# A change to a kernel

A Trainium2 kernel in Tile for eight cores. Each change is traced through the code before it is run; then its result is given, and at the end why.

## The inputs

From the reference program:

~~~python
D_MODEL = 1024
BATCH = 1
SEQ = 256
DEPTH = 2
CHUNK = 64
Q_BLOCK = 128
HEAD_DIM = 64
FOX_HEADS = 8
FOX_DIM = FOX_HEADS * HEAD_DIM
GLA_HEADS = 4
GLA_DK = 64
GLA_DV = 128
GLA_QK = GLA_HEADS * GLA_DK
GLA_V = GLA_HEADS * GLA_DV
GLA_RANK = 16
GLA_TAU = 16.0
MIX_WIDTH = FOX_DIM + GLA_V
IN_COLS = 3 * FOX_DIM + FOX_HEADS + 2 * GLA_QK + 2 * GLA_V + GLA_RANK
S5_GROUP = 16
S5_GROUPS = D_MODEL // S5_GROUP
S5_STATE = 64
D_FF = 2816
N_EXPERTS = 8
TOP_K = 2
EXPERT_FF = 2816
N_EVEN = (DEPTH + 1) // 2
N_ODD = DEPTH // 2
EPS = 1e-6
kernel_name = "fox_gla_s5_moe_adaln_hybrid"
~~~

The reference program's inputs, by name, type and shape, before any split over the cores:

~~~text
x: bfloat16 [1, 256, 1024]
c: bfloat16 [1, 1024]
e_norm_mix: bfloat16 [1, 1024]
e_mod_mix_w: bfloat16 [1, 1024, 3072]
e_mod_mix_b: bfloat16 [1, 3072]
e_w_in: bfloat16 [1, 1024, 3096]
e_fox_fb: bfloat16 [1, 8]
e_gla_w2: bfloat16 [1, 16, 256]
e_gla_b2: bfloat16 [1, 256]
e_gla_norm: bfloat16 [1, 128]
e_w_o: bfloat16 [1, 1024, 1024]
e_norm_ffn: bfloat16 [1, 1024]
e_mod_ffn_w: bfloat16 [1, 1024, 3072]
e_mod_ffn_b: bfloat16 [1, 3072]
e_ffn_gate: bfloat16 [1, 1024, 2816]
e_ffn_up: bfloat16 [1, 1024, 2816]
e_ffn_down: bfloat16 [1, 2816, 1024]
o_norm_mix: bfloat16 [1, 1024]
o_mod_mix_w: bfloat16 [1, 1024, 3072]
o_mod_mix_b: bfloat16 [1, 3072]
o_w_in: bfloat16 [1, 1024, 1024]
o_lam_re: bfloat16 [1, 64, 64]
o_lam_im: bfloat16 [1, 64, 64]
o_log_dt: bfloat16 [1, 64]
o_b_re: bfloat16 [1, 64, 64, 16]
o_b_im: bfloat16 [1, 64, 64, 16]
o_c_re: bfloat16 [1, 64, 16, 64]
o_c_im: bfloat16 [1, 64, 16, 64]
o_d_skip: bfloat16 [1, 1024]
o_w_glu: bfloat16 [1, 1024, 1024]
o_w_o: bfloat16 [1, 1024, 1024]
o_norm_ffn: bfloat16 [1, 1024]
o_mod_ffn_w: bfloat16 [1, 1024, 3072]
o_mod_ffn_b: bfloat16 [1, 3072]
o_router: bfloat16 [1, 1024, 8]
o_exp_gate: bfloat16 [1, 8, 1024, 2816]
o_exp_up: bfloat16 [1, 8, 1024, 2816]
o_exp_down: bfloat16 [1, 8, 2816, 1024]
final_norm: bfloat16 [1024]
~~~

## The kernel

This version passes the check below. Parts that the changes do not touch are left out, as marked.

~~~python
import math
import numpy as np
import concourse.bass as bass
from concourse import mybir
ALL = ("core_a", "core_b", "hbm")
GROUPS = [list(range(8))]
EPS = 1e-6
L = 8
NCH = 32
def input_shard_spec():
    col = (None, ALL)
    return {
        "e_norm_mix": col, "e_norm_ffn": col, "o_norm_mix": col, "o_norm_ffn": col,
        "o_d_skip": col, "final_norm": (ALL,),
        "e_w_o": (None, None, ALL), "o_w_in": (None, None, ALL),
        "o_w_glu": (None, None, ALL), "o_w_o": (None, None, ALL),
        "e_ffn_gate": (None, None, ALL), "e_ffn_up": (None, None, ALL),
        "e_ffn_down": (None, ALL, None),
        "e_fox_fb": col,
        "o_lam_re": (None, ALL, None), "o_lam_im": (None, ALL, None), "o_log_dt": col,
        "o_b_re": (None, ALL, None, None), "o_b_im": (None, ALL, None, None),
        "o_c_re": (None, ALL, None, None), "o_c_im": (None, ALL, None, None),
# ... lines 23 to 26 left out
def kernel(tc, ins, outs):
# ... lines 28 to 30 left out
    A = mybir.ActivationFunctionType
    O = mybir.AluOpType
    X = mybir.AxisListType
    V, S, G, T, SP = nc.vector, nc.scalar, nc.gpsimd, nc.tensor, nc.sync
    uid = [0]
    def nm(p="t"):
        uid[0] += 1
        return f"{p}{uid[0]}"
    pid = SP.partition_id()
    import contextlib
    with contextlib.ExitStack() as stack:
# ... lines 42 to 48 left out
        def open_pool(name, side="left", bufs=1):
            st = contextlib.ExitStack()
            pools[name] = (st, st.enter_context(tc.sbuf_pool(name=name, bufs=bufs, side=side, reuse_waits="tile")))
            return pools[name][1]
        def close_pool(name):
            pools[name][0].close()
        phase = [None]
        def C(shape, d=f32, n="c"):
            x = nm(n)
            return cp.tile(shape, d, name=x, tag=x)
        def W(shape, d=f32, tag=None):
            x = nm("w")
            return phase[0].tile(shape, d, name=x, tag=tag or x)
        def PS(tag, d=f32, cols=512):
            return psp.tile([128, cols], d, name=nm("ps"), tag=tag)
        def mm(out, lhsT, rhs, start, stop):
            return T.matmul(out, lhsT=lhsT, rhs=rhs, start=start, stop=stop, skip_group_check=True)
        def table(name):
            S.preload_act_table_set(name)
        act = S.activation
        def raw(t):
            return t[:].bitcast(dt.uint16) if t.dtype == f16 else t[:]
        def broadcast(pairs):
            with tc.collective(replica_groups=GROUPS, shared_outs=[d[:] for d, _ in pairs], sems=len(pairs)) as cc:
                ns = [cc.remote_dma_broadcast_einops(raw(d), raw(s_), remote_sem=cc.sems[i],
                                                     repeat="R p f -> S p R f")
                      for i, (d, s_) in enumerate(pairs)]
                for i, (d, _) in enumerate(pairs):
                    cc.wait_inc(cc.sems[i], ns[i], acquire=[d[:]])
        WL = 264
        def exchange(mh, ml):
            hh = rxp.tile([128, 8, mh.shape[1]], f16, name=nm("hh"), tag="rxh")
            hl = rxp.tile([128, 8, ml.shape[1]], f16, name=nm("hl"), tag="rxl")
            broadcast([(hh, mh), (hl, ml)])
            return hh, hl
        def alltoall(src, dst):
            with tc.collective(replica_groups=GROUPS, shared_outs=[dst[:]], sems=1) as cc:
                n = cc.remote_dma_broadcast_einops(dst[:], src[:], remote_sem=cc.sems[0],
                                                   rearrange="R P S F -> S P R F")
                cc.wait_inc(cc.sems[0], n, acquire=[dst[:]])
# ... lines 89 to 92 left out
        def P(pool, shape, d=f32):
            x = nm("p")
            return pool.tile(shape, d, name=x, tag=x)
        def Q5(shape, d=f32, tag=None):
            x = nm("q")
            return (pools["ffn"][1] if "ffn" in pools else ffnw).tile(shape, d, name=x, tag=tag or x)
        def S5(shape, d=f32, tag=None):
            x = nm("s")
            return s5p.tile(shape, d, name=x, tag=tag or x)
        table("natural_log_exp_and_others")
        win = ins["e_w_in"][0]
        def load_mod_w(name):
            w = mwp.tile([128, 8, 3, 128], bf16, name=nm("mw"), tag="mw")
            b = C([128, 3], bf16)
            h = (w, b, name)
            for s in range(2):
                load_mod_slice(h, s)
            SP.dma_start(out=b[:], in_=ins[name + "_b"][0].rearrange("(s n) -> n s", s=3)[bass.ds(pid * 128, 128), :])
            return h
        def load_mod_slice(h, s):
            w, _, name = h
            SP.dma_start(out=w[:, :, s, :], in_=ins[name + "_w"][0, :, bass.ds(pid * 128 + s * 1024, 128)]
                         .rearrange("(k p) n -> p k n", p=128))
        def vec(name):
            v = C([128, 1], bf16)
            ap = ins[name][:] if name == "final_norm" else ins[name][0]
            SP.dma_start(out=v[:], in_=ap.unsqueeze(1))
            return v
        def load_win(dst, off, n):
            SP.dma_start(out=dst, in_=win[:, bass.ds(off, n)].rearrange("(k p) n -> p k n", p=128))
        def load_sq(dst, name):
            SP.dma_start(out=dst[:], in_=ins[name][0].rearrange("(k p) n -> p k n", p=128))
        def hold(dst, after):
            V.tensor_copy(out=dst, in_=after)
        ccol = C([128, 8], bf16)
        SP.dma_start(out=ccol[:], in_=ins["c"][0].rearrange("(k p) -> p k", p=128))
        xs = C([128, 2, 128], bf16)
        xfull = W([128, 2, 1024], bf16)
        SP.dma_start(out=xfull[:], in_=ins["x"][0].rearrange("(i p) d -> p i d", p=128))
        SP.dma_start(out=xs[:], in_=ins["x"][0, :, bass.ds(pid * 128, 128)].rearrange("(i p) d -> p i d", p=128))
        mw_mix = load_mod_w("e_mod_mix")
        nw_mix = vec("e_norm_mix")
# ... lines 135 to 139 left out
        V.memset(wC[:], 0.0)
        SP.dma_start(out=wC[:, :, 0:16], in_=win[:, 3080:3096].rearrange("(k p) n -> p k n", p=128))
        load_win(wC[:, :, 32:33], pid + 1536, 1)
        load_win(wC[:, :, 64:128], pid * 64 + 2568, 64)
        load_win(wA[:, :, 0:64], pid * 64, 64)
        load_win(wA[:, :, 64:128], hp * 64 + 1544, 64)
        w2 = C([16, 64], bf16)
        SP.dma_start(out=w2[:], in_=ins["e_gla_w2"][0, :, bass.ds(hp * 64, 64)])
        b2 = C([128, 1], bf16)
        SP.dma_start(out=b2[64:128, :], in_=ins["e_gla_b2"][0, bass.ds(hp * 64, 64)].unsqueeze(1))
        fb = C([128, 1], bf16)
        SP.dma_start(out=fb[32:33, :], in_=ins["e_fox_fb"][:, :])
        ones = C([128, 128])
        V.memset(ones[:], 1.0)
        epsc = C([128, 1])
        V.memset(epsc[:], EPS)
        nhalf = C([128, 2])
        V.memset(nhalf[:], -0.5)
# ... lines 158 to 160 left out
        BA = Q5([128, 2, L, 4, 32], f16)
        CA = S5([128, 2, 4, L + 1, 32], f16)
        BB = Q5([128, 2, 4, 32], f16)
        KT = S5([128, L, 128], f16)
# ... lines 165 to 174 left out
        V.tensor_copy(out=c32[:], in_=ccol[:])
        ce = W([128, 8])
        V.tensor_scalar(out=ce[:], in0=c32[:], scalar1=-80.0, scalar2=None, op0=O.max)
        act(out=ce[:], in_=ce[:], func=A.Exp, scale=-1.0)
        V.tensor_scalar_add(ce[:], ce[:], 1.0)
        V.reciprocal(ce[:], ce[:])
# ... lines 181 to 183 left out
        V.tensor_copy(out=sc16[:, :, 0], in_=sc32[:])
        V.tensor_tensor(out=sc16[:, :, 1], in0=sc32[:], in1=sc16[:, :, 0], op=O.subtract)
        def mods_mm(h):
            w, b, _ = h
            p = PS("m")
            for s in range(2):
                for k in range(8):
                    mm(p[:, 2 * s:2 * s + 2], w[:, k, s, :], sc16[:, k, :], k == 0, k == 7)
            return p
        def mods_fin(h, p, normw):
            _, b, _ = h
            b1 = C([128, 1])
            V.tensor_scalar(out=b1[:], in0=b[:, 1:2], scalar1=1.0, scalar2=None, op0=O.add)
            t = C([128, 2])
            V.tensor_reduce(out=t[:], in_=p[:, 0:4].rearrange("p (s h) -> p s h", h=2), axis=X.X, op=O.add)
            a = C([128, 1])
            V.scalar_tensor_tensor(out=a[:], in0=t[:, 1:2], scalar=b1[:], in1=normw[:], op0=O.add, op1=O.mult)
            m = C([128, 1])
            V.tensor_tensor(out=m[:], in0=t[:, 0:1], in1=b[:, 0:1], op=O.add)
            return m, a
        def gate_mm(h):
            w, b, _ = h
            p = PS("m")
            for k in range(8):
                mm(p[:, 0:2], w[:, k, 2, :], sc16[:, k, :], k == 0, k == 7)
            return p
        def gate_fin(h, p):
            m = C([128, 1])
            V.tensor_reduce(out=m[:], in_=p[:, 0:2], axis=X.X, op=O.add)
            V.tensor_tensor(out=m[:], in0=m[:], in1=h[1][:, 2:3], op=O.add)
            return m
        def hilo2(mh, ml, src, scale=None):
            if scale is None:
                S.copy(out=mh[:], in_=src)
                V.tensor_tensor(out=ml[:, 0:256], in0=src, in1=mh[:], op=O.subtract)
            else:
                act(out=mh[:], in_=src, func=A.Copy, scale=scale)
                V.scalar_tensor_tensor(out=ml[:, 0:256], in0=src, scalar=scale, in1=mh[:], op0=O.mult,
                                       op1=O.subtract)
        def rstd_of(out, ss, n):
            act(out=out, in_=ss, func=A.Ln, scale=1.0 / n, bias=epsc[64:128, :])
            act(out=out, in_=out, func=A.Exp, scale=-0.5)
        def rstd_small(out, ss, n):
            V.tensor_scalar(out=out, in0=ss, scalar1=1.0 / n, scalar2=EPS, op0=O.mult, op1=O.add)
            G.tensor_tensor(out=out, in0=out, in1=nhalf[:], op=O.pow)
        wz = C([128, 512], bf16)
        V.memset(wz[:], 0.0)
        def warm(n, tag="m"):
            p = PS(tag) if n else None
            for _ in range(n):
                mm(p[:], wz[:, 0:128], wz[:], True, True)
        sq = W([128, 1024], bf16)
        ssx = W([128, 2])
        sq2 = W([128, 1024], bf16)
        act(out=sq[:], in_=xfull[:, 0, :], func=A.Square, accum_out=ssx[:, 0:1])
        V.scalar_tensor_tensor(out=sq2[:], in0=xfull[:, 1, :], scalar=1.0, in1=xfull[:, 1, :],
                               op0=O.mult, op1=O.mult, accum_out=ssx[:, 1:2])
        rx0 = W([128, 2])
        rstd_small(rx0[:], ssx[:], 1024.0)
        identb = C([128, 128], bf16)
        V.tensor_copy(out=identb[:], in_=ident[:])
        xn = W([128, 2, 128])
        for i in range(2):
            V.tensor_scalar(out=xn[:, i, :], in0=xs[:, i, :], scalar1=rx0[:, i:i + 1], scalar2=None, op0=O.mult)
        pt = PS("g")
        for i in range(2):
            T.transpose(pt[:, i * 128:(i + 1) * 128], xn[:, i, :], ident[:])
        ptx = PS("u", bf16, 1024)
        for i in range(2):
            T.transpose(ptx[:, i * 128:(i + 1) * 128], xs[:, i, :], identb[:])
        m_mix, a_mix = mods_fin(mw_mix, mods_mm(mw_mix), nw_mix)
        mh1, ml1 = W([128, 256], f16), W([128, 256], f16)
        act(out=mh1[:], in_=pt[:, 0:256], func=A.Identity, scale=a_mix[:], bias=m_mix[:])
        h32 = W([128, 256])
        V.tensor_scalar(out=h32[:], in0=pt[:, 0:256], scalar1=a_mix[:], scalar2=m_mix[:], op0=O.mult, op1=O.add)
        V.tensor_tensor(out=ml1[:], in0=h32[:], in1=mh1[:], op=O.subtract)
        warm(8)
        h1 = exchange(mh1, ml1)
        mneg = C([128, 128], bf16)
        G.affine_select(out=mneg[:], in_=zeros[:], pattern=[[-1, 128]], compare_op=O.is_ge, fill=-1e30,
                        base=0, channel_multiplier=1)
        G.affine_select(out=mc[:], in_=mc[:], pattern=[[1, 256]], compare_op=O.is_ge, fill=0.0,
                        base=0, channel_multiplier=-1)
        iota = C([128, 128])
        G.iota(iota[:], pattern=[[1, 128]], base=0, channel_multiplier=0,
               allow_small_or_imprecise_dtypes=True)
        trib = C([128, 128], bf16)
        G.affine_select(out=trib[:], in_=ones[:], pattern=[[1, 128]], compare_op=O.is_gt, fill=0.0,
                        base=0, channel_multiplier=-1)
        hold(wB[0:1, 0, 64:65], ml1[0:1, 0:1])
        lreb, limb, ldtb = C([128, 4], bf16), C([128, 4], bf16), C([128, 4], bf16)
        def load_two(dst, src):
            for two in range(2):
                SP.dma_start(out=dst[two * 64:two * 64 + 64], in_=src[two])
        load_win(wB[:, :, 64:128], hp * 64 + 1800, 64)
        load_win(wB[:, :, 0:64], pid * 64 + 512, 64)
        load_two(ldtb, [ins["o_log_dt"][0].rearrange("(gp two) -> two gp", two=2)[i].partition_broadcast(64)
                        for i in range(2)])
        load_win(wV[:, :, 64:128], pid * 64 + 2056 + 64 - (pid % 2) * 128, 64)
        load_two(lreb, ins["o_lam_re"][0].rearrange("(gp two) s -> two s gp", two=2))
        load_win(wV[:, :, 128:192], pid * 64 + 2056, 64)
        load_two(limb, ins["o_lam_im"][0].rearrange("(gp two) s -> two s gp", two=2))
        load_win(wV[:, :, 0:64], pid * 64 + 1024, 64)
        gn = C([128, 1], bf16)
        SP.dma_start(out=gn[64:128, :], in_=ins["e_gla_norm"][0, bass.ds((pid % 2) * 64, 64)].unsqueeze(1))
        mw_ffn = load_mod_w("e_mod_ffn")
        nw_ffn = vec("e_norm_ffn")
        br, bi = C([128, 4, 16], bf16), C([128, 4, 16], bf16)
        cnat = C([128, 2, 64], bf16)
        wo = C([128, 8, 128], bf16)
        SP.dma_start(out=wo[0:64, :, :], in_=ins["e_w_o"][0, 0:512, :].rearrange("(k p) n -> p k n", p=64))
        load_two(br, ins["o_b_re"][0].rearrange("(gp two) s k -> two s gp k", two=2))
        SP.dma_start(out=wo[64:128, :, :], in_=ins["e_w_o"][0, 512:1024, :].rearrange("(k p) n -> p k n", p=64))
        load_two(bi, ins["o_b_im"][0].rearrange("(gp two) s k -> two s gp k", two=2))
        load_mod_slice(mw_mix, 2)
        SP.dma_start(out=cnat[:, 0, :], in_=ins["o_c_re"][0].rearrange("g k s -> (g k) s"))
        SP.dma_start(out=cnat[:, 1, :], in_=ins["o_c_im"][0].rearrange("g k s -> (g k) s"))
        mw_s5 = load_mod_w("o_mod_mix")
        nw_s5 = vec("o_norm_mix")
        wg = P(ffnw, [128, 8, 384], bf16)
        wu = P(ffnw, [128, 8, 384], bf16)
        V.memset(wg[:, :, 352:384], 0.0)
        V.memset(wu[:, :, 352:384], 0.0)
        xT = C([128, 256])
        V.tensor_copy(out=xT[:], in_=ptx[:, 0:256])
        identh = C([128, 128], f16)
        V.tensor_copy(out=identh[:], in_=ident[:])
# ... lines 311 to 316 left out
        BAT = S5([128, 2 * L, 128], f16)
        def shift_cols(ml, m):
            V.tensor_copy(out=ml[:, 256:257], in_=m[:, 0:1])
            V.tensor_tensor(out=ml[:, 257:258], in0=m[:, 0:1], in1=ml[:, 256:257], op=O.subtract)
        def proj(p, wt, rows, h, n=256):
            for i in range(2):
                for k in range(8):
                    mm(p[0:rows, 0:n], wt[:, k, 0:rows], h[i][:, k, 0:n], i == 0 and k == 0, i == 1 and k == 7)
        pA, pB, pC = PS("g"), PS("u"), PS("y")
        proj(pC, wC, 128, h1)
        glr = W([16, 2, 256], f16)
        S.copy(out=glr[:, 0, :], in_=pC[0:16, 0:256])
        V.tensor_tensor(out=glr[:, 1, :], in0=pC[0:16, 0:256], in1=glr[:, 0, :], op=O.subtract)
        pL = PS("m")
        for i in range(2):
            for k in range(8):
                mm(pA[:, 0:256], wA[:, k, :], h1[i][:, k, 0:256], i == 0 and k == 0, i == 1 and k == 7)
            if i == 0:
                for h in range(2):
# ... lines 336 to 340 left out
        V.tensor_scalar(out=gc[g6, :], in0=pC[g6, 0:256], scalar1=-80.0, scalar2=None, op0=O.max)
        act(out=lat[g6, :], in_=pL[g6, 0:256], func=A.Abs, bias=b2[g6, :])
        act(out=lat[g6, :], in_=lat[g6, :], func=A.Exp, scale=-1.0)
        V.tensor_scalar(out=la[g6, :], in0=pL[g6, 0:256], scalar1=b2[g6, :], scalar2=0.0, op0=O.add, op1=O.min)
        act(out=lat[g6, :], in_=lat[g6, :], func=A.Ln, bias=1.0)
        cum = W([128, 256])
        bcum = W([128, 256])
        V.tensor_tensor(out=la[g6, :], in0=la[g6, :], in1=lat[g6, :], op=O.subtract)
        act(out=lt[f1, :], in_=pC[f1, 0:256], func=A.Abs, bias=fb[f1, :])
        V.tensor_tensor_scan(out=bcum[g6, :], data0=onesr[g6, :], data1=la[g6, :], initial=0.0,
                             op0=O.mult, op1=O.add)
        act(out=lt[f1, :], in_=lt[f1, :], func=A.Exp, scale=-1.0)
        act(out=lt[f1, :], in_=lt[f1, :], func=A.Ln, bias=1.0)
        NK = 4 * (L + 1)
        NB = 4 * NCH
# ... lines 356 to 363 left out
        G.tensor_add(den[:], den[:], dn2[:])
        act(out=dts[:], in_=ldtb[:], func=A.Exp)
        TWO_PI_HI, TWO_PI_LO, MAGIC = 6.28125, 2 * math.pi - 6.28125, 12582912.0
        def reduce_angle(t, n):
            qf_ = Q5([128, n])
            G.tensor_scalar(out=qf_[:], in0=t, scalar1=1.0 / (2 * math.pi), scalar2=MAGIC, op0=O.mult, op1=O.add)
            G.tensor_scalar(out=qf_[:], in0=qf_[:], scalar1=-MAGIC, scalar2=None, op0=O.add)
            qh = Q5([128, n])
            for c in (-TWO_PI_HI, -TWO_PI_LO):
                G.tensor_scalar(out=qh[:], in0=qf_[:], scalar1=c, scalar2=None, op0=O.mult)
                G.tensor_add(t, t, qh[:])
            G.tensor_scalar(out=t, in0=t, scalar1=3.1415925, scalar2=-3.1415925, op0=O.min, op1=O.max)
# ... lines 376 to 395 left out
        V.tensor_scalar(out=nref[g6, 0:3], in0=bcum[g6, 63:192:64], scalar1=-T16, scalar2=None, op0=O.mult)
        V.tensor_scalar(out=pref[g6, 0:3], in0=bcum[g6, 63:192:64], scalar1=T16, scalar2=None, op0=O.mult)
        V.tensor_scalar(out=lf[f1, :], in0=pC[f1, 0:256], scalar1=fb[f1, :], scalar2=0.0, op0=O.add, op1=O.min)
        eq, ek = W([128, 384]), W([128, 384])
        for j, c in enumerate((0, 2)):
            b = slice(j * 128, (j + 1) * 128)
            act(out=eq[g6, b], in_=bcum[g6, b], func=A.Exp, scale=T16, bias=nref[g6, c:c + 1])
            act(out=ek[g6, b], in_=bcum[g6, b], func=A.Exp, scale=-T16, bias=pref[g6, c:c + 1])
        act(out=eq[g6, 256:384], in_=bcum[g6, 128:256], func=A.Exp, scale=T16, bias=nref[g6, 1:2])
        act(out=ek[g6, 256:384], in_=bcum[g6, 0:128], func=A.Exp, scale=-T16, bias=pref[g6, 1:2])
        qg, kg = W([128, 384]), W([128, 384])
        BIG = 1e26
        kf = W([64, 256], f16)
        V.tensor_tensor(out=lf[f1, :], in0=lf[f1, :], in1=lt[f1, :], op=O.subtract)
# ... lines 410 to 413 left out
        V.tensor_tensor(out=qg[g6, 256:384], in0=eq[g6, 256:384], in1=pA[g6, 128:256], op=O.mult)
        V.tensor_tensor(out=kg[g6, 256:384], in0=ek[g6, 256:384], in1=pB[g6, 0:128], op=O.mult)
        act(out=qf[:], in_=pA[0:64, 0:256], func=A.Copy, scale=0.125)
        S.copy(out=kf[:], in_=pB[0:64, 0:256])
        V.tensor_tensor_scan(out=cum[f1, :], data0=onesr[f1, :], data1=lf[f1, :], initial=0.0,
                             op0=O.mult, op1=O.subtract)
        chi, clo = W([128, 256], f16), W([128, 256], f16)
        V.tensor_scalar(out=chi[f1, :], in0=cum[f1, :], scalar1=0.0625, scalar2=None, op0=O.mult)
        V.scalar_tensor_tensor(out=clo[f1, :], in0=cum[f1, :], scalar=0.0625, in1=chi[f1, :], op0=O.mult,
                               op1=O.subtract)
# ... lines 424 to 426 left out
        for i in range(2):
            pv = PS("y" if i == 0 else "m")
            pvs.append(pv)
            for h in range(2):
                for k in range(8):
                    mm(pv[:, 0:192], h1[h][:, k, i * 128:(i + 1) * 128], wV[:, k, :],
                       k == 0 and h == 0, k == 7 and h == 1)
        mh2, ml2 = C([128, 256], f16), C([128, WL], f16)
        pS = PS("y")
# ... lines 436 to 446 left out
        for i in range(2):
            S.copy(out=vf[:, i, :], in_=pvs[i][:, 0:64])
            S.copy(out=vg[:, i, :], in_=pvs[i][:, 64:192])
        act(out=eg[g6, :], in_=gc[g6, :], func=A.Exp, scale=-1.0)
        act(out=eg[g6, :], in_=eg[g6, :], func=A.Ln, bias=1.0)
        act(out=eg[g6, :], in_=eg[g6, :], func=A.Exp, scale=-1.0)
        negm, ssum = W([128, 2]), W([128, 2])
        pe = W([128, 2, 256], f16)
        osq = W([128, 256], bf16)
        for i in range(2):
            n = 128 * (i + 1)
            o = 0 if i == 0 else 128
            V.tensor_reduce(out=negm[:, i:i + 1], in_=pS[:, o:o + n], axis=X.X, op=O.max, negate=True)
        aT = W([128, 384], f16)
        V.tensor_tensor(out=aT[:, 0:256], in0=pG[:, 0:256], in1=mc[:], op=O.mult)
        V.tensor_tensor(out=aT[:, 256:384], in0=pG[:, 256:384], in1=mc[:, 0:128], op=O.mult)
# ... lines 463 to 465 left out
        for i in range(2):
            n = 128 * (i + 1)
            o = 0 if i == 0 else 128
            act(out=pe[:, i, 0:n], in_=pS[:, o:o + n], func=A.Exp, bias=negm[:, i:i + 1],
                accum_out=ssum[:, i:i + 1])
        act(out=osq[:], in_=pO[:, 0:256], func=A.Square)
        sg = W([128, 256])
        V.tensor_tensor(out=sg[g6, :], in0=eg[g6, :], in1=gc[g6, :], op=O.mult)
# ... lines 474 to 479 left out
            V.tensor_scalar(out=dgr[:, i, :], in0=identh[:], scalar1=rs[:, i:i + 1], scalar2=None, op0=O.mult)
        pT = PS("g")
        mm(pT[:, 0:128], pe[:, 0, 0:128], dgr[:, 0, :], True, True)
        mm(pT[:, 128:256], pe[:, 1, 0:128], dgr[:, 1, :], True, True)
        mm(pT[:, 256:384], pe[:, 1, 128:256], dgr[:, 1, :], True, True)
        pSS = PS("y")
        mm(pSS[:, 0:256], onesb[:], osq[:], True, True)
        pmf = mods_mm(mw_ffn)
        rg = W([128, 256])
        rstd_of(rg[g6, :], pSS[g6, 0:256], 128.0)
        warm(1, "u")
        pTs = W([128, 384], f16)
        V.tensor_copy(out=pTs[:], in_=pT[:, 0:384])
        mix = W([128, 256])
        V.scalar_tensor_tensor(out=mix[g6, :], in0=pO[g6, 0:256], scalar=gn[g6, :], in1=sg[g6, :],
                               op0=O.mult, op1=O.mult)
        pF = PS("g")
        mm(pF[0:64, 0:256], vf[:, 0, :], pTs[:, 0:256], True, False)
        mm(pF[0:64, 128:256], vf[:, 1, :], pTs[:, 256:384], False, True)
        V.tensor_tensor(out=mix[g6, :], in0=mix[g6, :], in1=rg[g6, :], op=O.mult)
        m_ffn, a_ffn = mods_fin(mw_ffn, pmf, nw_ffn)
        V.memset(ml2[:, 258:WL], 0.0)
        shift_cols(ml2, m_ffn)
        S.copy(out=mh2[g6, :], in_=mix[g6, :])
        S.copy(out=mh2[0:64, :], in_=pF[0:64, 0:256])
        V.tensor_tensor(out=ml2[g6, 0:256], in0=mix[g6, :], in1=mh2[g6, :], op=O.subtract)
        V.tensor_tensor(out=ml2[0:64, 0:256], in0=pF[0:64, 0:256], in1=mh2[0:64, :], op=O.subtract)
        warm(2, "u")
        pgmix, pms5 = gate_mm(mw_mix), mods_mm(mw_s5)
        pc = PS("g", bf16, 1024)
        for ri in range(2):
            for two in range(2):
                T.transpose(pc[two * 64:two * 64 + 64, ri * 128:(ri + 1) * 128], cnat[:, ri, :], identb[:])
        warm(6, "u")
        h2 = exchange(mh2, ml2)
        G.memset(KT[:], 0.0)
        hold(wg[0:1, 0, 0:1], ml2[0:1, 0:1])
        SP.dma_start(out=wg[:, :, 0:352], in_=ins["e_ffn_gate"][0].rearrange("(k p) n -> p k n", p=128))
        SP.dma_start(out=wu[:, :, 0:352], in_=ins["e_ffn_up"][0].rearrange("(k p) n -> p k n", p=128))
        act(out=mag[:], in_=xk[:], func=A.Exp)
        table("silu_and_others")
        g_mix = gate_fin(mw_mix, pgmix)
        m_s5, a_s5 = mods_fin(mw_s5, pms5, nw_s5)
        cT = Q5([128, 2, 4, 16])
        for two in range(2):
            sl = slice(two * 64, two * 64 + 64)
            V.tensor_copy(out=cT[sl, :, :, :], in_=pc[sl, 0:256]
                          .rearrange("p (ri gp two k) -> p ri gp two k", ri=2, gp=4, two=2)[:, :, :, two, :])
        trig = S5([128, 2, NK + NB])
        shalf = Q5([128, NK + NB])
        act(out=trig[:, 0, :], in_=ang[:], func=A.Sin)
        act(out=shalf[:], in_=ang[:], func=A.Sin, scale=0.5)
        V.tensor_mul(shalf[:], shalf[:], shalf[:])
        V.tensor_scalar(out=trig[:, 1, :], in0=shalf[:], scalar1=-2.0, scalar2=1.0, op0=O.mult, op1=O.add)
        pre_, pim_ = Q5([128, 4, L + 1]), Q5([128, 4, L + 1])
        V.tensor_mul(pre_[:], mag[:], trig[:, 1, 0:NK].rearrange("p (g k) -> p g k", g=4))
        V.tensor_mul(pim_[:], mag[:], trig[:, 0, 0:NK].rearrange("p (g k) -> p g k", g=4))
        cc2, ss2 = S5([128, 2, NB]), S5([128, 2, NB])
        rho = S5([128, 4, NCH])
        def tables():
            for h in range(2):
                V.tensor_copy(out=cc2[:, h, :], in_=trig[:, 1, NK:])
            V.tensor_copy(out=ss2[:, 0, :], in_=trig[:, 0, NK:])
            V.tensor_scalar(out=ss2[:, 1, :], in0=trig[:, 0, NK:], scalar1=-1.0, scalar2=None, op0=O.mult)
            V.tensor_copy(out=rho[:], in_=mag[:, :, L:L + 1].to_broadcast([128, 4, NCH]))
            V.memset(rho[:, :, 0:1], 0.0)
        def norm_message(a, shm, early=False):
            mh, ml = C([128, 260 if early else 256], f16), C([128, WL], f16)
            sqt = C([128, 256], bf16)
            act(out=mh[:, 0:256], in_=xT[:], func=A.Copy, scale=a[:])
            V.tensor_tensor(out=sqt[:], in0=xT[:], in1=xT[:], op=O.mult)
            pss = PS("m")
            for i in range(2):
                mm(pss[:, i:i + 1], sqt[:, i * 128:(i + 1) * 128], onesb[:, 0:1], True, True)
            V.memset(ml[:, 256:WL], 0.0)
            if shm is not None:
                shift_cols(ml, shm)
            V.tensor_copy(out=mh[:, 256:260].bitcast(f32) if early else ml[:, 260:264].bitcast(f32), in_=pss[:, 0:2])
            V.scalar_tensor_tensor(out=ml[:, 0:256], in0=xT[:], scalar=a[:], in1=mh[:, 0:256], op0=O.mult,
                                   op1=O.subtract)
            return mh, ml
        def rstd_bcast(rx, early=False):
            ss = C([128, 2])
            V.tensor_reduce(out=ss[:], in_=(rx[0][:, :, 256:260] if early else rx[1][:, :, 260:264]).bitcast(f32).rearrange("p r i -> p i r"),
                            axis=X.X, op=O.add)
            r = C([128, 2])
            rstd_small(r[:], ss[:], 1024.0)
            dg = C([128, 2, 128])
            V.tensor_tensor(out=dg[:], in0=ident[:].unsqueeze(1).to_broadcast([128, 2, 128]),
                            in1=r[:].unsqueeze(2).to_broadcast([128, 2, 128]), op=O.mult)
            return dg
        def rstd_mm(dg):
            p = PS("m")
            mm(p[:, 0:256], ones[:], dg[:].rearrange("p i t -> p (i t)"), True, True)
            rb = C([128, 256])
            S.copy(out=rb[:], in_=p[:, 0:256])
            return rb
        def slab(tag, wt, src):
            p = PS(tag)
            proj(p, wt, 128, src)
            return p
        py = slab("y", wo, h2)
        V.scalar_tensor_tensor(out=xT[:], in0=py[:, 0:256], scalar=g_mix[:], in1=xT[:], op0=O.mult, op1=O.add)
        warm(4)
        mh3, ml3 = norm_message(a_ffn, m_s5)
        pbias = PS("m")
        for g, wt in enumerate((wg, wu)):
            for f in range(3):
                j = (g * 3 + f) * 2
                for k in range(8):
                    mm(pbias[:, j:j + 2], wt[:, k, f * 128:(f + 1) * 128], h2[1][:, k, 256:258], k == 0, k == 7)
        warm(4)
        h3 = exchange(mh3, ml3)
        close_pool("early")
        phase[0] = open_pool("ffn", "right")
        es = {"g": ins["o_exp_gate"][0, 0].rearrange("(k p) n -> p k n", p=128),
              "u": ins["o_exp_up"][0, 0].rearrange("(k p) n -> p k n", p=128),
              "d": ins["o_exp_down"][0, 0].rearrange("(f p) n -> p f n", p=128)}
        Wg, Wu, Wd = [], [], []
        plan = [(c, i) for i in range(11) for c in "gud"]
        slot = [0]
        def expert_load(n, after):
            for i in range(n):
                which, q = plan.pop(0)
                lst = {"g": Wg, "u": Wu, "d": Wd}[which]
                n_ = slot[0]
                slot[0] += 1
                pool = wgp if n_ < 11 else pools["expu" if n_ < 22 else "expd" if n_ < 31 else "expd2"][1]
                shape = [128, 2, 1024] if which == "d" else [128, 8, 256]
                t = pool.tile(shape, bf16, name=f"W{which}{q}", tag=f"W{which}{q}")
                lst.append(t)
                if i == 0:
                    hold(t[0:1, 0, 0:1], after)
                src = es[which][:, 2 * q:2 * q + 2, :] if which == "d" else es[which][:, :, q * 256:(q + 1) * 256]
                SP.dma_start(out=t[:], in_=src)
        wi5, wgl, wo5 = S5([128, 8, 128], bf16), S5([128, 8, 128], bf16), S5([128, 8, 128], bf16)
        wd = P(pools["ffn"][1], [128, 3, 1024], bf16)
        hold(wd[0:1, 0, 0:1], ml3[0:1, 0:1])
        for f in range(3):
            r = min(128, 352 - f * 128)
            SP.dma_start(out=wd[0:r, f, :], in_=ins["e_ffn_down"][0, f * 128:f * 128 + r, :])
        load_sq(wi5, "o_w_in")
        load_mod_slice(mw_ffn, 2)
        load_mod_slice(mw_s5, 2)
        mw_moe = load_mod_w("o_mod_ffn")
        load_mod_slice(mw_moe, 2)
        nw_moe = vec("o_norm_ffn")
        load_sq(wgl, "o_w_glu")
        load_sq(wo5, "o_w_o")
        dsk = vec("o_d_skip")
        routb = C([128, 8], bf16)
        SP.dma_start(out=routb[:], in_=ins["o_router"][0])
        fnw = vec("final_norm")
        eh8 = nc.inline_tensor(np.eye(8, dtype="float32"), name="onehot8")
        eh = C([128, 8])
        SP.dma_start(out=eh[:], in_=eh8[bass.ds(pid, 1), :].to_broadcast([128, 8]))
        expert_load(3, ml3[0:1, 0:1])
        def cmul_parts(ar, ai, cr_, ci_, shape):
            t = [Q5(shape) for i in range(4)]
            return t, [lambda e: e.tensor_mul(t[0][:], ar, cr_), lambda e: e.tensor_mul(t[1][:], ai, ci_),
                       lambda e: e.tensor_mul(t[2][:], ar, ci_), lambda e: e.tensor_mul(t[3][:], ai, cr_)]
        sh = [128, 4, L + 1, 16]
        tCA, mCA = cmul_parts(pre_[:].unsqueeze(3).to_broadcast(sh), pim_[:].unsqueeze(3).to_broadcast(sh),
                              cT[:, 0].unsqueeze(2).to_broadcast(sh), cT[:, 1].unsqueeze(2).to_broadcast(sh), sh)
        for o in mCA:
            o(G)
        t1, t2, nr = Q5([128, 4]), Q5([128, 4]), Q5([128, 4])
        fre, fim = Q5([128, 4]), Q5([128, 4])
        V.tensor_scalar(out=nr[:], in0=pre_[:, :, 1], scalar1=-1.0, scalar2=None, op0=O.add)
        ni = pim_[:, :, 1]
        V.tensor_mul(t1[:], nr[:], lre[:])
        V.tensor_mul(t2[:], ni, lim[:])
        V.tensor_add(t1[:], t1[:], t2[:])
        V.tensor_mul(fre[:], t1[:], den[:])
        V.tensor_mul(t1[:], ni, lre[:])
        V.tensor_mul(t2[:], nr[:], lim[:])
        V.tensor_sub(t1[:], t1[:], t2[:])
        V.tensor_mul(fim[:], t1[:], den[:])
        bbr, bbi = Q5([128, 4, 16]), Q5([128, 4, 16])
        sh = [128, 4, 16]
        tb, ops = cmul_parts(fre[:].unsqueeze(2).to_broadcast(sh), fim[:].unsqueeze(2).to_broadcast(sh), br[:], bi[:],
                             sh)
        for o in ops:
            o(V)
        V.tensor_sub(bbr[:], tb[0][:], tb[1][:])
        V.tensor_add(bbi[:], tb[2][:], tb[3][:])
        halves = [(slice(two * 64, two * 64 + 64), slice(two * 16, two * 16 + 16)) for two in range(2)]
        for sl, ks in halves:
            V.tensor_copy(out=BB[sl, 0, :, ks], in_=bbr[sl])
            V.tensor_copy(out=BB[sl, 1, :, ks], in_=bbi[sl])
        bias = W([128, 6])
        V.tensor_reduce(out=bias[:], in_=pbias[:, 0:12].rearrange("p (j h) -> p j h", h=2), axis=X.X, op=O.add)
        fact = W([128, 3, 2, 256], f16)
        def gate_up(f):
            fo = f * 128
            pg, pu = PS("g"), PS("u")
            for h in range(2):
                for p, wt in ((pg, wg), (pu, wu)):
                    for k in range(8):
                        mm(p[:, 0:256], wt[:, k, fo:fo + 128], h3[h][:, k, 0:256], k == 0 and h == 0, k == 7 and h == 1)
            return pg, pu
        def glu_out(f, pg, pu, rb):
            gt, ut = W([128, 256], tag=f"gt{f % 2}"), W([128, 256], tag=f"ut{f % 2}")
            V.tensor_tensor(out=gt[:], in0=pg[:, 0:256], in1=rb[:], op=O.mult)
            act(out=gt[:], in_=gt[:], func=A.Silu, bias=bias[:, f:f + 1])
            V.tensor_tensor(out=ut[:], in0=pu[:, 0:256], in1=rb[:], op=O.mult)
            V.scalar_tensor_tensor(out=ut[:], in0=ut[:], scalar=bias[:, 3 + f:4 + f], in1=gt[:], op0=O.add,
                                   op1=O.mult)
            S.copy(out=fact[:, f, 0, :], in_=ut[:])
            V.tensor_tensor(out=fact[:, f, 1, :], in0=ut[:], in1=fact[:, f, 0, :], op=O.subtract)
        def down(f, t0=0, t1=256):
            r = 96 if f == 2 else 128
            for j in range(8):
                o = (j % 2) * 256
                for h in range(2):
                    mm(yps[j // 2][:, o + t0:o + t1], wd[0:r, f, j * 128:(j + 1) * 128], fact[0:r, f, h, t0:t1],
                       f == 0 and h == 0 and j % 2 == 0, f == 2 and h == 1)
        dg3 = rstd_bcast(h3)
        pgu0 = gate_up(0)
        rb = rstd_mm(dg3)
        yps = [PS("y"), PS("y"), PS("m"), PS("m")]
        pgu1 = gate_up(1)
        glu_out(0, *pgu0, rb)
        sh = [128, L, 4, 16]
        lp = [t[:, :, 0:L].rearrange("p g l -> p l g").unsqueeze(3).to_broadcast(sh) for t in (pre_, pim_)]
        tBA, mBA = cmul_parts(lp[0], lp[1], bbr[:].unsqueeze(1).to_broadcast(sh), bbi[:].unsqueeze(1).to_broadcast(sh),
                              sh)
        for o in mBA:
            o(G)
        for sl, ks in halves:
            V.tensor_sub(CA[sl, 0, :, :, ks], tCA[0][sl], tCA[1][sl])
            V.scalar_tensor_tensor(out=CA[sl, 1, :, :, ks], in0=tCA[2][sl], scalar=-1.0, in1=tCA[3][sl],
                                   op0=O.mult, op1=O.subtract)
        down(0)
        glu_out(1, *pgu1, rb)
        pgu2 = gate_up(2)
        for sl, ks in halves:
            G.tensor_sub(BA[sl, 0, :, :, ks], tBA[0][sl], tBA[1][sl])
        for sl, ks in halves:
            V.tensor_add(BA[sl, 1, :, :, ks], tBA[2][sl], tBA[3][sl])
        down(1)
        glu_out(2, *pgu2, rb)
        parts, prxs = [], []
        for hf in range(2):
            ts = slice(hf * 128, hf * 128 + 128)
            down(2, hf * 128, hf * 128 + 128)
            part, prx = W([128, 8, 128]), W([128, 8, 128])
            for q in range(4):
                (S.copy if q % 2 else V.tensor_copy)(out=part[:, 2 * q:2 * q + 2, :], in_=yps[q][:]
                                                     .rearrange("p (j t) -> p j t", j=2)[:, :, ts])
            parts.append(part)
            prxs.append(prx)
        with tc.collective(replica_groups=GROUPS, shared_outs=[p[:] for p in prxs], sems=2) as cc:
            ns = [cc.remote_dma_broadcast_einops(prxs[i][:], parts[i][:], remote_sem=cc.sems[i],
                                                 rearrange="R P S F -> S P R F") for i in range(2)]
            for i in range(2):
                cc.wait_inc(cc.sems[i], ns[i], acquire=[prxs[i][:]])
        expert_load(1, parts[1][0:1, 7, 0:1])
        table("gelu_apprx_tanh_and_others")
        tables()
        pgf, pgs = gate_mm(mw_ffn), gate_mm(mw_s5)
        ysum = W([128, 256])
        V.tensor_reduce(out=ysum[:, 0:128], in_=prxs[0][:].rearrange("p r t -> p t r"), axis=X.X, op=O.add)
        g_ffn = gate_fin(mw_ffn, pgf)
        g_s5 = gate_fin(mw_s5, pgs)
# ... lines 745 to 758 left out
        warm(4, "u")
        V.tensor_reduce(out=ysum[:, 128:256], in_=prxs[1][:].rearrange("p r t -> p t r"), axis=X.X, op=O.add)
        V.scalar_tensor_tensor(out=xT[:], in0=ysum[:], scalar=g_ffn[:], in1=xT[:], op0=O.mult, op1=O.add)
        mh5, ml5 = norm_message(a_s5, None, True)
        pb5 = PS("m")
        for k in range(8):
            mm(pb5[:, 0:2], wi5[:, k, :], h3[1][:, k, 256:258], k == 0, k == 7)
        warm(6)
        h5 = exchange(mh5, ml5)
# ... lines 768 to 770 left out
        V.tensor_copy(out=BAT[:, 0:L, :].rearrange("p l s -> p (l s)"), in_=pb[0][:])
# ... lines 772 to 779 left out
        bias5 = W([128, 1])
        V.tensor_reduce(out=bias5[:], in_=pb5[:, 0:2], axis=X.X, op=O.add)
        dsk3 = W([128, 1])
        V.tensor_copy(out=dsk3[:], in_=dsk[:])
        dg5 = rstd_bcast(h5, True)
        pu5, prb = PS("g"), PS("m")
        for i in range(2):
            for k in range(8):
                mm(pu5[:, 0:256], wi5[:, k, :], h5[i][:, k, 0:256], i == 0 and k == 0, i == 1 and k == 7)
            if i == 0:
                mm(prb[:, 0:256], ones[:], dg5[:].rearrange("p i t -> p (i t)"), True, True)
# ... lines 791 to 793 left out
        V.tensor_tensor(out=u32[:], in0=pu5[:, 0:256], in1=rb5[:], op=O.mult)
        expert_load(4, u32[0:1, 0:1])
        u16 = W([128, NCH, L], f16)
        for g in range(4):
            r = slice(g * 32, (g + 1) * 32)
            o = u16m[r, g, :, :].rearrange("p n j -> p (n j)")
            if g % 2:
                act(out=o, in_=u32[r, :], func=A.Identity, bias=bias5[r, :])
            else:
                V.tensor_scalar(out=o, in0=u32[r, :], scalar1=bias5[r, :], scalar2=None, op0=O.add)
        act(out=u16[:].rearrange("p n j -> p (n j)"), in_=u32[:], func=A.Identity, bias=bias5[:])
        du = W([128, 256])
        V.tensor_scalar(out=du[:], in0=u32[:], scalar1=bias5[:], scalar2=dsk3[:], op0=O.add, op1=O.mult)
# ... lines 807 to 819 left out
        V.tensor_tensor(out=t_c[:], in0=pv2, in1=cc2[:], op=O.mult)
        V.tensor_tensor(out=t_s[:, 0, :], in0=pv2[:, 1, :], in1=ss2[:, 0, :], op=O.mult)
        V.tensor_tensor(out=t_s[:, 1, :], in0=pv2[:, 0, :], in1=ss2[:, 1, :], op=O.mult)
        V.tensor_tensor(out=t_c[:], in0=t_c[:], in1=t_s[:], op=O.add)
# ... lines 824 to 827 left out
        V.tensor_tensor(out=t_s[:, 0, :], in0=wsc[:, 1, :], in1=ss2[:, 1, :], op=O.mult)
        V.tensor_tensor(out=t_s[:, 1, :], in0=wsc[:, 0, :], in1=ss2[:, 0, :], op=O.mult)
        V.tensor_tensor(out=t_c[:], in0=wsc[:], in1=cc2[:], op=O.mult)
        sst = W([128, 2, 4, NCH], f16)
        V.tensor_tensor(out=sst[:].rearrange("p r g n -> p r (g n)"), in0=t_c[:], in1=t_s[:], op=O.add)
# ... lines 833 to 838 left out
        V.tensor_tensor(out=y32[:], in0=py5[:, 0:256], in1=du[:], op=O.add)
# ... lines 840 to 845 left out
        V.tensor_tensor(out=ml6[:, 0:256], in0=yg[:], in1=mh6[:], op=O.subtract)
# ... lines 847 to 849 left out
        V.tensor_scalar(out=yg[:], in0=yg[:], scalar1=0.5, scalar2=None, op0=O.mult)
        r32 = C([128, 8])
        V.tensor_copy(out=r32[:], in_=routb[:])
        aR = C([128, 8])
        V.tensor_scalar(out=aR[:], in0=r32[:], scalar1=a_moe[:], scalar2=None, op0=O.mult)
        shb = C([128, 128])
        V.tensor_scalar(out=shb[:], in0=ones[:], scalar1=m_moe[:, 0:1], scalar2=None, op0=O.mult)
        fn32 = C([128, 1])
        V.tensor_copy(out=fn32[:], in_=fnw[:])
        pz = slab("g", wgl, h6)
        shk = C([128, 8])
        V.tensor_reduce(out=shk[:], in_=h6[1][:, :, 256:258], axis=X.X, op=O.add)
        expert_load(1, shk[0:1, 0:1])
        ze = W([128, 256])
        act(out=ze[:], in_=pz[:, 0:256], func=A.Tanh, scale=0.5)
        y2 = W([128, 256])
        V.scalar_tensor_tensor(out=y2[:], in0=ze[:], scalar=1.0, in1=yg[:], op0=O.add, op1=O.mult)
# ... lines 867 to 871 left out
        NP = 26
# ... lines 873 to 877 left out
        V.scalar_tensor_tensor(out=xT[:], in0=po[:, 0:256], scalar=g_s5[:], in1=xT[:], op0=O.mult, op1=O.add)
# ... lines 879 to 882 left out
        xa8 = W([128, 256], f16)
        act(out=xa8[:], in_=xT[:], func=A.Copy, scale=a_moe[:])
        sq8 = W([128, 256], bf16)
        V.tensor_tensor(out=sq8[:], in0=xT[:], in1=xT[:], op=O.mult)
# ... lines 887 to 895 left out
        V.tensor_copy(out=msg8[:, 256:MW8].bitcast(f32), in_=p8[:, 0:NP])
# ... lines 897 to 904 left out
        pay = W([128, NP])
        V.tensor_reduce(out=pay[:], in_=h8[:, :, 256:MW8].bitcast(f32).rearrange("p r i -> p i r"), axis=X.X,
                        op=O.add)
        r8 = W([128, 2])
        rstd_small(r8[:], pay[:, 0:2], 1024.0)
        lg = W([128, 2, 8])
        top = W([128, 2, 8])
# ... lines 912 to 922 left out
        V.tensor_tensor(out=selb[:], in0=lown[:], in1=top[:, :, 1], op=O.is_ge)
        V.tensor_tensor(out=sel[:], in0=lown[:], in1=top[:, :, 1], op=O.is_ge)
        srs = W([128, 2])
        V.tensor_tensor(out=srs[:], in0=sel[:], in1=r8[:], op=O.mult)
# ... lines 927 to 932 left out
        V.tensor_copy(out=pos[:], in_=ppos[:, 0:2])
        NF = 22
        gate = W([128, 2])
        cnt = W([1, 2], i32)
        def gate_and_count():
            d12 = W([128, 2])
            V.tensor_tensor(out=d12[:], in0=top[:, :, 0], in1=top[:, :, 1], op=O.subtract)
            sg2 = W([128, 2])
            act(out=sg2[:], in_=d12[:], func=A.Tanh, scale=0.5)
            is1 = W([128, 2])
            V.tensor_tensor(out=is1[:], in0=lown[:], in1=top[:, :, 0], op=O.is_ge)
            V.tensor_scalar(out=is1[:], in0=is1[:], scalar1=2.0, scalar2=-1.0, op0=O.mult, op1=O.add)
            V.tensor_tensor(out=gate[:], in0=sg2[:], in1=is1[:], op=O.mult)
            V.tensor_scalar(out=gate[:], in0=gate[:], scalar1=0.5, scalar2=0.5, op0=O.mult, op1=O.add)
            V.tensor_tensor(out=gate[:], in0=gate[:], in1=sel[:], op=O.mult)
        part8 = W([128, 8, 256], f16)
        slots = T.shape_register(0)
        def expert_pass(ps_):
# ... lines 951 to 963 left out
            for kk in range(2):
# ... lines 965 to 970 left out
                for k4 in range(4):
                    k = kk * 4 + k4
                    if k % 2:
                        act(out=hg[:, k, :], in_=ph_[:, k4 * 128:(k4 + 1) * 128], func=A.Identity,
                                     bias=shk[:, k:k + 1])
                    else:
                        V.tensor_scalar(out=hg[:, k, :], in0=ph_[:, k4 * 128:(k4 + 1) * 128],
# ... lines 978 to 983 left out
            def gate_up_pair(q):
                pgu = fixed[q % 4] if ps_ == 0 else PS("g" if q % 2 else "u")
                for h, wt in enumerate((Wg[q], Wu[q])):
                    for f in range(2):
                        for k in range(8):
                            po_, ri_ = pgu[:, h * 256 + f * 128:h * 256 + (f + 1) * 128], hg[:, k, :]
                            if ps_ == 0:
                                po_, ri_ = po_.shape_from_register(slots), ri_.shape_from_register(slots)
                            mm(po_, wt[:, k, f * 128:(f + 1) * 128], ri_, k == 0, k == 7)
                ex = W([128, 256], tag=f"ex{q % 2}")
                act(out=ex[:], in_=pgu[:, 0:256], func=A.Silu)
# ... lines 995 to 997 left out
            def down_pair(q):
                for f in range(2):
                    for hh, py_ in ((0, py0), (1, py1)):
                        mm(py_[:], acts[q][:, f, :], Wd[q][:, f, hh * 512:(hh + 1) * 512], q == 0 and f == 0,
                           q == NF // 2 - 1 and f == 1)
            for q in range(NF // 2):
                gate_up_pair(q)
# ... lines 1005 to 1041 left out
        V.scalar_tensor_tensor(out=xT[:], in0=ysum8[:, 0:256], scalar=g_moe[:], in1=xT[:], op0=O.mult,
                               op1=O.add)
        xf = W([128, 256], tag="xa")
        V.tensor_scalar(out=xf[:], in0=xT[:], scalar1=fn32[:], scalar2=None, op0=O.mult)
# ... lines 1046 to 1055 left out
        V.tensor_copy(out=msg9[:, 256:260].bitcast(f32), in_=p9[:, 0:2])
        h9 = rxp.tile([128, 8, 260], f16, name="h9", tag="rxl")
        broadcast([(h9, msg9)])
        ss9 = W([128, 2])
        V.tensor_reduce(out=ss9[:], in_=h9[:, :, 256:260].bitcast(f32).rearrange("p r i -> p i r"), axis=X.X,
                        op=O.add)
        r9 = W([128, 2])
        rstd_small(r9[:], ss9[:], 1024.0)
        ob = W([128, 2, 8, 128], bf16)
        for i in range(2):
            V.tensor_scalar(out=ob[:, i, :, :], in0=h9[:, :, i * 128:(i + 1) * 128], scalar1=r9[:, i:i + 1],
                            scalar2=None, op0=O.mult)
            SP.dma_start(out=outs[0][0, i * 128:(i + 1) * 128, :], in_=ob[:, i, :, :].rearrange("p r d -> p (r d)"))
        close_pool("moe")
        close_pool("expd2")
# ... lines 1071 to 1073 left out
~~~

## The check

Each version is built for the chip and then run in the instruction-level simulator with its race detector on. The run must end, and the outputs must be finite and agree with the reference within bounds. A version can fail by a data race, a semaphore race, a deadlock, NaN or inf, wrong values, a read of memory that it has not written, or a refusal by the build. The simulator fills memory that was never written with NaN and refuses most reads of bytes that still belong to an earlier tile. Tile gives a tile its slot at its first write; tiles of one tag take their slots in the order in which the code first writes them, while other ready work may be reordered; a deadlock over slots is found when the kernel is built.

## Change 1, to the kernel above

~~~diff
--- before.py
+++ after.py
@@ -239,7 +239,8 @@
         V.scalar_tensor_tensor(out=sq2[:], in0=xfull[:, 1, :], scalar=1.0, in1=xfull[:, 1, :],
                                op0=O.mult, op1=O.mult, accum_out=ssx[:, 1:2])
         rx0 = W([128, 2])
-        rstd_small(rx0[:], ssx[:], 1024.0)
+        act(out=rx0[:], in_=ssx[:], func=A.Ln, scale=1.0 / 1024.0, bias=epsc[:])
+        act(out=rx0[:], in_=rx0[:], func=A.Exp, scale=-0.5)
         identb = C([128, 128], bf16)
         V.tensor_copy(out=identb[:], in_=ident[:])
         xn = W([128, 2, 128])
@@ -515,7 +516,6 @@
         G.memset(KT[:], 0.0)
         hold(wg[0:1, 0, 0:1], ml2[0:1, 0:1])
         SP.dma_start(out=wg[:, :, 0:352], in_=ins["e_ffn_gate"][0].rearrange("(k p) n -> p k n", p=128))
-        SP.dma_start(out=wu[:, :, 0:352], in_=ins["e_ffn_up"][0].rearrange("(k p) n -> p k n", p=128))
         act(out=mag[:], in_=xk[:], func=A.Exp)
         table("silu_and_others")
         g_mix = gate_fin(mw_mix, pgmix)
@@ -614,7 +614,8 @@
                 SP.dma_start(out=t[:], in_=src)
         wi5, wgl, wo5 = S5([128, 8, 128], bf16), S5([128, 8, 128], bf16), S5([128, 8, 128], bf16)
         wd = P(pools["ffn"][1], [128, 3, 1024], bf16)
-        hold(wd[0:1, 0, 0:1], ml3[0:1, 0:1])
+        hold(wu[0:1, 0, 0:1], ml3[0:1, 0:1])
+        SP.dma_start(out=wu[:, :, 0:352], in_=ins["e_ffn_up"][0].rearrange("(k p) n -> p k n", p=128))
         for f in range(3):
             r = min(128, 352 - f * 128)
             SP.dma_start(out=wd[0:r, f, :], in_=ins["e_ffn_down"][0, f * 128:f * 128 + r, :])
@@ -670,13 +671,15 @@
         bias = W([128, 6])
         V.tensor_reduce(out=bias[:], in_=pbias[:, 0:12].rearrange("p (j h) -> p j h", h=2), axis=X.X, op=O.add)
         fact = W([128, 3, 2, 256], f16)
+        def proj_f(wt, p, f, h):
+            for k in range(8):
+                mm(p[:, 0:256], wt[:, k, f * 128:(f + 1) * 128], h3[h][:, k, 0:256], k == 0 and h == 0,
+                   k == 7 and h == 1)
         def gate_up(f):
-            fo = f * 128
             pg, pu = PS("g"), PS("u")
-            for h in range(2):
-                for p, wt in ((pg, wg), (pu, wu)):
-                    for k in range(8):
-                        mm(p[:, 0:256], wt[:, k, fo:fo + 128], h3[h][:, k, 0:256], k == 0 and h == 0, k == 7 and h == 1)
+            for p, wt in ((pg, wg), (pu, wu)):
+                for h in range(2):
+                    proj_f(wt, p, f, h)
             return pg, pu
         def glu_out(f, pg, pu, rb):
             gt, ut = W([128, 256], tag=f"gt{f % 2}"), W([128, 256], tag=f"ut{f % 2}")
@@ -695,10 +698,15 @@
                     mm(yps[j // 2][:, o + t0:o + t1], wd[0:r, f, j * 128:(j + 1) * 128], fact[0:r, f, h, t0:t1],
                        f == 0 and h == 0 and j % 2 == 0, f == 2 and h == 1)
         dg3 = rstd_bcast(h3)
-        pgu0 = gate_up(0)
+        pgu0, pgu1 = (PS("g"), PS("u")), (PS("g"), PS("u"))
+        for h in range(2):
+            for f, p in ((0, pgu0[0]), (1, pgu1[0])):
+                proj_f(wg, p, f, h)
         rb = rstd_mm(dg3)
         yps = [PS("y"), PS("y"), PS("m"), PS("m")]
-        pgu1 = gate_up(1)
+        for f, p in ((0, pgu0[1]), (1, pgu1[1])):
+            for h in range(2):
+                proj_f(wu, p, f, h)
         glu_out(0, *pgu0, rb)
         sh = [128, L, 4, 16]
         lp = [t[:, :, 0:L].rearrange("p g l -> p l g").unsqueeze(3).to_broadcast(sh) for t in (pre_, pim_)]
~~~

### Trace

1. The diff, hunk by hunk.
   - Hunk 1: `rstd_small(rx0[:], ssx[:], 1024.0)` (VectorE, then GpSimd pow) becomes two ScalarE activations, Ln then Exp, on `rx0` `[128, 2]` with bias `epsc[:]`.
   - Hunk 2: the load of `wu[:, :, 0:352]` from `e_ffn_up` is deleted from its place after `h2 = exchange(mh2, ml2)`.
   - Hunk 3: `hold(wd[0:1, 0, 0:1], ...)` becomes `hold(wu[0:1, 0, 0:1], ml3[0:1, 0:1])`, followed by the `wu` load, after `h3 = exchange(mh3, ml3)` and `close_pool("early")`.
   - Hunk 4: `gate_up` is rewritten over a helper `proj_f(wt, p, f, h)`; per bank, h now runs inside the weight loop.
   - Hunk 5: `pgu0` and `pgu1` are taken together, two tiles each of tags "g" and "u"; all `wg` products go first, then `rstd_mm` and `yps`, then all `wu` products.

2. Hunk 1. Is every operand written and legal? `epsc = C([128, 1])` gets `V.memset(epsc[:], EPS)` before this point and covers all 128 partitions. `ssx[:, 0:1]` comes from the Square's `accum_out` and `ssx[:, 1:2]` from the VectorE `accum_out`, so both columns exist. The value is exp(-0.5 * ln(ss/1024 + EPS)), the same quantity as the pow of -0.5. Ln and Exp share a set: the Trainium skill's ScalarE page says `natural_log_exp_and_others` has both, and `table("natural_log_exp_and_others")` is issued at the start. The two activations form a RAW pair on one engine through `rx0`, a tile whose accesses Tile orders with semaphores. `rstd_of` already computes in this form, so the precision matches a use elsewhere. The hunk closes on the memset and the table line.

3. Hunks 2 and 3, the moved write. Which lines write `wu`? It is created by `wu = P(ffnw, [128, 8, 384], bf16)`. The first write is `V.memset(wu[:, :, 352:384], 0.0)`, 32 of the 384 columns in each of the 8 k rows. The next writes, after the change, are `hold(wu[0:1, 0, 0:1], ml3[0:1, 0:1])` (one element) and the DMA into `wu[:, :, 0:352]`. Both stand after `close_pool("early")`, hence after `h3 = exchange(mh3, ml3)`.

4. Which lines read `wu`? Besides `proj_f(wu, ...)` there is the bias block, which the diff does not touch. It stands before the exchange of h3:
   `for g, wt in enumerate((wg, wu)):` / `for f in range(3):` / `mm(pbias[:, j:j + 2], wt[:, k, f * 128:(f + 1) * 128], h2[1][:, k, 256:258], k == 0, k == 7)`.
   By hand: g=0, f=0..2 reads `wg`, loaded by the line kept in hunk 2, columns 0:352 plus the zeroed 352:384. Then g=1, f=0, k=0 gives j = 6 and reads `wu[:, 0, 0:128]`. The middle trip, f=1, k=4, j=8, reads `wu[:, 4, 128:256]`. The last, f=2, k=7, j=10, reads `wu[:, 7, 256:384]`, of which only 352:384 is written.

5. Can the moved load still be ordered ahead of these matmuls? Tile derives dependencies from the order in which the code accesses a tile, so a write traced after a read is a WAR: the hold and the DMA wait for the `pbias` matmuls, and not the reverse. Besides, the hold takes `ml3`, written by `norm_message(a_ffn, m_s5)`, and that alone would not reverse the order of the tracked accesses. So on every schedule the matmuls for g=1 read 352 of 384 columns before any write.

6. Could another write under the same name have filled columns 0:352 earlier? Lines 311 to 316 and other omitted stretches lie between the tile's creation and the bias block. The printed part of the old kernel loads `wu` once, in the line that hunk 2 removes, and that load was the one serving `pbias`. The kernel's omitted lines would have no reason to load it a second time, but they are not shown; the forecast rests on the printed lines. `hold(wg[0:1, 0, 0:1], ml2[0:1, 0:1])` touches `wg` only.

7. What follows from the read? `pbias[:, 6:12]` is `wu` times the shift columns. `V.tensor_reduce(out=bias[:], in_=pbias[:, 0:12]...)` carries it into `bias[:, 3:6]`, and `glu_out` adds `bias[:, 3 + f:4 + f]` to the up half. Never-written memory holds NaN in the simulator, so NaN would spread to `fact` and the outputs if the read itself were let through. The check names a read of unwritten memory as a failure in itself, and it comes before any NaN lands in an output.

8. The dropped `hold(wd...)`. `wd` then has its first write in its DMA, which writes rows 0:128 for f=0, 1 and 0:96 for f=2. `down` reads with `r = 96 if f == 2 else 128`, so no unwritten rows are read. The hold only delayed the load; the close is the value of `r`.

9. Hunks 4 and 5, PSUM. Does holding two "g" and two "u" tiles starve anything? The code already held `pgu0` and `pgu1` together before `glu_out(0, ...)`, so two slots per tag were in use at that point. First writes by tag: "g" takes `pgu0[0]` then `pgu1[0]`; "u" takes `pgu0[1]` then `pgu1[1]`, the same as creation order. `rstd_mm` uses an "m" tile that `S.copy` reads before the two "m" tiles of `yps` are written. `gate_up(2)` comes after `glu_out(0, ...)`, which reads the first "g" and "u" tiles.

10. Accumulation flags. For `wg`, h=0 covers f=0 then f=1, then h=1; start is at `k == 0 and h == 0`, once per bank, and the interleaved groups lie in different tiles. The PSUM page of the Trainium skill says a `first_mm` clears the bits of its own bank only, so neither group loses its sum. Sixteen products enter each bank, as before.

11. Weighing. The softmax-like and PSUM changes close. One fault is met on every schedule: the `g = 1` bias matmuls read `wu[:, :, 0:352]` while only `wu[:, :, 352:384]` has been written, since the load now follows them. The forecast is a read of memory never written, with NaN in the outputs as the next most likely report.

Verdict before the run: it reads memory that it has not written, or goes out of bounds (chance of passing: 3 in 100).

### Result

The version read memory that it had not written, or went out of bounds.

~~~text
concourse.bass_interp.WorkerFailure: Worker process crashed during simulation: 1 (exit code 1), 2 (exit code 1), 3 (exit code 1), 4 (exit code 1), 5 (exit code 1), 6 (exit code 1), 7 (exit code 1), 8 (exit code 1)
Worker 1 raised RuntimeError: Attempt to read data for sbuf tensor p68_309 (id: 69) accessed memory that's uninitialized
(The other workers' errors are in this exception's `raised`, and on stderr.)
~~~

## Trying a fix

Steps 3 to 5 found this fault. The message names `p68_309` (id: 69), likely `wu`, a `p`-named tile, read by the g=1 matmuls ahead of its moved load. The repair must read `wu` after that load, with the shift columns of `h2` saved beforehand.

~~~diff
--- before.py
+++ after.py
@@ -583,10 +583,13 @@
         warm(4)
         mh3, ml3 = norm_message(a_ffn, m_s5)
-        pbias = PS("m")
-        for g, wt in enumerate((wg, wu)):
+        hs2 = C([128, 8, 2], f16)
+        V.tensor_copy(out=hs2[:], in_=h2[1][:, :, 256:258])
+        def bias_mm(wt):
+            p = PS("m")
             for f in range(3):
-                j = (g * 3 + f) * 2
                 for k in range(8):
-                    mm(pbias[:, j:j + 2], wt[:, k, f * 128:(f + 1) * 128], h2[1][:, k, 256:258], k == 0, k == 7)
+                    mm(p[:, 2 * f:2 * f + 2], wt[:, k, f * 128:(f + 1) * 128], hs2[:, k, :], k == 0, k == 7)
+            return p
+        pbias = bias_mm(wg)
         warm(4)
         h3 = exchange(mh3, ml3)
@@ -670,5 +673,5 @@
             V.tensor_copy(out=BB[sl, 1, :, ks], in_=bbi[sl])
         bias = W([128, 6])
-        V.tensor_reduce(out=bias[:], in_=pbias[:, 0:12].rearrange("p (j h) -> p j h", h=2), axis=X.X, op=O.add)
+        V.tensor_reduce(out=bias[:, 0:3], in_=pbias[:, 0:6].rearrange("p (j h) -> p j h", h=2), axis=X.X, op=O.add)
         fact = W([128, 3, 2, 256], f16)
         def proj_f(wt, p, f, h):
@@ -704,4 +707,6 @@
                 proj_f(wg, p, f, h)
         rb = rstd_mm(dg3)
+        pbu = bias_mm(wu)
+        V.tensor_reduce(out=bias[:, 3:6], in_=pbu[:, 0:6].rearrange("p (j h) -> p j h", h=2), axis=X.X, op=O.add)
         yps = [PS("y"), PS("y"), PS("m"), PS("m")]
         for f, p in ((0, pgu0[1]), (1, pgu1[1])):
~~~

Every read of `wu` now follows its load and the zeroed columns. Both bias halves are reduced before `glu_out(0, ...)`. `pbu` takes an "m" slot after `rstd_mm` and releases it before `down(0)` first writes `yps`. `hs2` costs 32 bytes per partition, and the `h2` slot is not held past the exchange. The remaining risks are SBUF space in the left-out pools and a second fault hidden by the first, such as the new Ln and Exp pair moving a routing choice; both look small. Chance of passing: 84 in 100.

The patched version passed the check.

The pass confirms the diagnosis and that `wu` was the tile, which the try could only call likely. The patch cures the fault: `bias_mm(wu)` follows the load. It keeps the change whole and gives up one copy into `hs2`, 32 bytes per partition and one more "m" tile. It was not run on a chip. Hunk 1's Ln and Exp pair passed with the rest, so no run tested it alone. The try says the repair "must" save the shift columns of `h2` first; no run shows that, because the buffer count of `rxp`, which decides how long `h2` may be held, is in the left-out lines.

## Why change 1 failed

The rule that decides the case comes from the check's statement and from Tile's code order: a matmul's read of never-written bytes is refused, and a write that the code places after a read waits for that read. Before the change, the `wu` load stood after `h2 = exchange(mh2, ml2)`, ahead of the bias loop, and that order alone protected the loop.

A chip would be harmed (not run): `bias[:, 3:6]` would hold products of leftover bytes, and `glu_out` adds them to the up half.

The trace in hindsight. The forecast was right, and so was its cause. Steps 4 and 5 decided it and hold. Step 11 says "The softmax-like and PSUM changes close"; the changed factor in hunk 1 is the RMS-norm scale `rx0`, not a softmax. Step 6 partly rested on a guess, that left-out lines "would have no reason to load it a second time"; the refusal and the pass of the patched version, which only orders the `wu` bias products after the moved load, bear it out. The patched version keeps the interleaved matmul order of steps 9 and 10 and the Ln and Exp pair of step 2; neither stopped the check.

To carry over. When a load is moved later, list every reader of the tile, including lines the diff leaves alone such as a loop over a tuple of tiles, and check that each still follows the write of the bytes that it reads.
